# A change to a kernel

A Trainium2 kernel in raw Bass. Each change is traced through the code before it is run; then its result is given, and at the end why.

## The inputs

From the reference program:

~~~python
D_MODEL = 1024
BATCH = 1
SEQ = 256
DEPTH = 2
MEM_LEN = 256
CONV_CH = D_MODEL // 4
CONV_WIDTH = 31
CONV_PAD = (CONV_WIDTH - 1) // 2
DIFF_HEADS = 4
DIFF_W = D_MODEL // 2
DIFF_DV = DIFF_W // DIFF_HEADS
DIFF_DH = DIFF_DV // 2
DIFF_QK_W = DIFF_HEADS * 2 * DIFF_DH
MEM_HEADS = 4
MEM_W = D_MODEL // 4
MEM_DH = MEM_W // MEM_HEADS
MIX_W = CONV_CH + DIFF_W + MEM_W
IN_W = 2 * CONV_CH + 2 * DIFF_QK_W + DIFF_W + MEM_W
D_FF = 4 * D_MODEL
N_BUCKETS = 32
MAX_DISTANCE = 128
Q_BLOCK = 128
ALPHA = (2.0 * DEPTH) ** 0.25
BETA = (8.0 * DEPTH) ** -0.25
LN_EPS = 1e-5
DEPTH_2 = 1
CHUNK = 64
EPS = 1e-6
ATTN_HEADS = 16
HEAD_DIM = 64
Q_RANK = 256
KV_RANK = 128
IDX_HEADS = 16
IDX_DIM = 64
TOPK_MAX = 256
NUM_BUCKETS = 32
D_INNER = 2 * D_MODEL
SSD_HEADDIM = 64
SSD_HEADS = D_INNER // SSD_HEADDIM
SSD_GROUPS = 8
D_STATE = 128
CONV_W = 4
CONV_DIM = D_INNER + 2 * SSD_GROUPS * D_STATE
D_FF_2 = -(-8 * D_MODEL // (3 * 256)) * 256
IN_COLS = int(sum(IN_SIZES))
def setup_inputs(seed=0):
    out = dict(first_inputs(seed))
    for name, value in second_inputs(seed + 1).items():
        if name != "x":
            out[name + "_2"] = value
    return out
def setup_inputs(seed=0):
    import zlib
    import numpy as np
    out = dict(_drawn_inputs(seed))
    spreads = {}
    factors = {'conv_b': 7.12,
     'conv_ln_g': 8.0,
     'conv_ln_b': 8.0,
     'lambda_q1': 3.715,
     'lambda_k1': 3.048,
     'lambda_q2': 4.105,
     'lambda_k2': 4.213,
     'diff_norm_g': 8.0,
     'post_norm_mix_2': 3.797,
     'pre_norm_ffn_2': 2.833,
     'post_norm_ffn_2': 4.113,
     'q_norm_2': 5.859,
     'kv_norm_2': 8.0,
     'rel_bias_2': 4.253,
     'kidx_norm_2': 6.589,
     'conv_b_2': 8.0,
     'd_skip_2': 3.568,
     'ssd_norm_2': 4.002}
    for name, (base, spread) in spreads.items():
        noise = np.random.default_rng([zlib.crc32(name.encode()), seed]).standard_normal(out[name].shape)
        drawn = base * np.exp(spread * noise) if base else spread * noise
        out[name] = __import__('jax').numpy.asarray(drawn.astype(out[name].dtype))
    for name, factor in factors.items():
        out[name] = (out[name] * factor).astype(out[name].dtype)
    return out
~~~

## The kernel

This version passes the check below. Parts that the changes do not touch are left out, as marked.

~~~python
from contextlib import ExitStack
import numpy as np
import concourse.bass as bass
from concourse import mybir
ALU = mybir.AluOpType
ACT = mybir.ActivationFunctionType
F32 = mybir.dt.float32
I32 = mybir.dt.int32
X = mybir.AxisListType.X
P = 128
T = 256
TT = T // P
D = 1024
DC = D // P
DEPTH = 2
# ... lines 16 to 22 left out
RING = 3
ACCS = 4
UCOLS = 512
UROWS = 8
LAYER_UNITS = 30
# ... lines 28 to 30 left out
H, Q = T // 2, UCOLS // 2
UP_UNITS, DOWN_UNITS = FF // UCOLS, 2 * (FF // (UROWS * P))
FFN_UNITS = UP_UNITS + DOWN_UNITS
GROUPS = UP_UNITS + 2
# ... lines 35 to 68 left out
SSD_HEADS = 32
SSD_GROUPS = 8
# ... lines 71 to 76 left out
KEPT = 384
# ... lines 78 to 90 left out
    units += [[("w_ffn_in_2", 0, 8, c, 256, 0), ("w_ffn_in_2", 0, 8, FF2 + c, 256, 256)] for c in range(0, FF2, 256)]
    units += [[("w_ffn_out_2", k, min(8, FC2 - k), c, UCOLS, 0)] for c in range(0, D, UCOLS) for k in range(0, FC2, 8)]
    return units
BLOCK_UNITS = block_units()
EARLY_BIAS = 3
BIAS_END = (2, 4, 6, 12, 14, 16, 18, 20)
# ... lines 97 to 103 stand in the diff
            continue
        depth = {"w_o_ssd_2": 2 * DC, "w_ffn_out_2": FC2}.get(name, DC)
        tail.append((n, group, kn // 2, k0 == 0, k0 + kn == depth))
# ... lines 107 to 116 stand in the diff
    return sum(not unit[4] for unit in TAIL[:n])
def arrived(n):
    before = 16 * DEPTH * LAYER_UNITS // RING
    return before + 16 * sum(len(BLOCK_UNITS[m]) for m in range(n % RING, n + 1, RING))
class Steps:
    def __init__(self, engine, semaphore):
# ... lines 123 to 131 left out
def build(nc, a, out, stop=None):
    with ExitStack() as ctx:
        def sb(name, shape, dt=F32):
            return ctx.enter_context(nc.sbuf_tensor(name, shape, dt))
        def sem(name):
            return ctx.enter_context(nc.semaphore(name))
        ring = sb("ring", [P, RING, UROWS, UCOLS])
# ... lines 139 to 147 left out
        ysq = sb("ysq", [P, DC, T])
        st = sb("st", [P, 2, T])
        stw = sb("stw", [P, 2, T])
        hid = sb("hid", [P, FC, T])
        big = sb("big", [P, 32, T])
# ... lines 153 to 186 left out
        kvn = sb("kvn", [P, T])
# ... lines 188 to 194 left out
        dtp = sb("dtp", [P, TT, SSD_HEADS])
        da = sb("da", [P, TT, SSD_HEADS])
        acum = sb("acum", [P, TT, SSD_HEADS])
        acumT = work[0:SSD_HEADS, 13, :]
        acum_rows = [[pre[:, 0, :, 0:T], pre[:, 1, :, 0:T]], [adm[:, :, :], upad[:, :, 0:T]]]
# ... lines 200 to 202 left out
        latsq = [big[:, 22:24, :], big[:, 24:26, :]]
        latr = [big[:, 26:28, :], big[:, 28:29, :]]
        isc, iwork = big[:, 12:14, :], big[:, 14:16, :]
        relu2 = work[:, 0:8, :].rearrange("p (a b) t -> p a b t", a=4)
        bias2 = hid[:, :, :].rearrange("p (t h) s -> p t h s", t=TT)
        xtok2 = hid[:, 0:16, :].rearrange("p a b -> p (a b)").rearrange("p (t d) -> p t d", t=TT)
# ... lines 209 to 214 stand in the diff
        ztmp = work[:, 0:4, :].rearrange("p (a b) t -> p a b t", a=2)
        hid2 = big[:, 0:FC2, :]
        otok = hid[:, 16:24, :].rearrange("p a b -> p (a b)").rearrange("p (t d) -> p t d", t=TT)
        mod = sb("mod", [P, DEPTH, 24])
        silc = sb("silc", [P, 2, DC])
        ada_rows = pre[:, :, :, :].rearrange("p a b c -> p (a b c)")[:, 0:2 * UCOLS].rearrange("p (i n) -> p i n", i=2)
# ... lines 221 to 223 left out
        prow = ysq[:, 0:3, :].rearrange("p a (b c) -> p (a b) c", c=P)
# ... lines 225 to 240 left out
        acc = [ctx.enter_context(nc.psum_tensor(f"acc{i}", [P, 2, T], F32)) for i in range(ACCS)]
        scr = [ctx.enter_context(nc.psum_tensor(f"scr{i}", [P, 2, T], F32)) for i in range(2)]
        ptb = ctx.enter_context(nc.psum_tensor("ptb", [P, 4, P], F32))
        pvw = ctx.enter_context(nc.psum_tensor("pvw", [P, 4, P], F32))
        pvb = pvw[:, 0:2, :]
        pv_z = pvw[:, :, :].rearrange("p (h a) b -> p h (a b)", h=2)
# ... lines 247 to 251 left out
        out_bank = [[acc[OUT_BANKS[2 * t + i]][:, :, :].rearrange("p a b -> p (a b)") for i in range(2)] for t in range(TT)]
        back_low, back_high = scr[0][:, :, :].rearrange("p a b -> p (a b)"), ptb[:, :, :].rearrange("p a b -> p (a b)")
# ... lines 254 to 263 left out
        sz = [b.rearrange("p a t -> p (a t)").rearrange("p (k t) -> p k t", t=H) for b in (
# ... lines 265 to 295 left out
        mem_half_in, dve_begun, pe_begun, act_begun, coef_ready = map(sem, (
            "mem_half_in", "dve_begun", "pe_begun", "act_begun", "coef_ready"))
        dve_stats = sem("dve_stats")
        consts_in, x_in, mem_in, small_in, bias_out, bias_in = map(sem, (
            "consts_in", "x_in", "mem_in", "small_in", "bias_out", "bias_in"))
        loaded = [sem(f"loaded{i}") for i in range(RING)]
        used = sem("used")
        filled = sem("filled")
# ... lines 304 to 315 left out
        conv_done, cstat, csub, csq_ready, cnorm, cexp = map(sem, (
            "conv_done", "cstat", "csub", "csq_ready", "cnorm", "cexp"))
        y_ready, rstd_ready, yn_ready = map(sem, ("y_ready", "rstd_ready", "yn_ready"))
        out_ready, stored = sem("out_ready"), sem("stored")
        xb_ready, tok_full, mean_ready, tok_rstd, nmr_ready = map(sem, ("xb_ready", "tok_full", "mean_ready", "tok_rstd", "nmr_ready"))
        ytok_low, ytok_high, back_low_full, back_high_full, xlow_ready, xhigh_ready = map(sem, (
            "ytok_low", "ytok_high", "back_low_full", "back_high_full", "xlow_ready", "xhigh_ready"))
        rows_in, xaff_ready, mean2_ready, tok2_rstd, nmr2_ready = map(sem, (
            "rows_in", "xaff_ready", "mean2_ready", "tok2_rstd", "nmr2_ready"))
        ytok2_low, ytok2_high, back2_low_full, back2_high_full, x2low_ready, x2high_ready = map(sem, (
            "ytok2_low", "ytok2_high", "back2_low_full", "back2_high_full", "x2low_ready", "x2high_ready"))
        t_ready, t_free, sx_ready, sh_ready = map(sem, ("t_ready", "t_free", "sx_ready", "sh_ready"))
        ma_full, mb_full, mc_full, mz_full = map(sem, ("ma_full", "mb_full", "mc_full", "mz_full"))
        ma_free, mb_free, mc_free, mz_free = map(sem, ("ma_free", "mb_free", "mc_free", "mz_free"))
        c_step, relu_done = sem("c_step"), sem("relu_done")
        gains_ready, gains_out, gains_in = map(sem, ("gains_ready", "gains_out", "gains_in"))
        ygain_ready = sem("ygain_ready")
        gate_done, mix_step, ms_full, ms_ln = map(sem, ("gate_done", "mix_step", "ms_full", "ms_ln"))
        pos_in, consts2_in = sem("pos_in"), sem("consts2_in")
        xsq_sum = sem("xsq_sum")
        xsq_ready, h2_ready, lat_act, lat_ready = map(sem, ("xsq_ready", "h2_ready", "lat_act", "lat_ready"))
        blk_ready, step_ready = sem("blk_ready"), sem("step_ready")
        i_full, relu_ready, relu_used = map(sem, ("i_full", "relu_ready", "relu_used"))
        pre_used, silu_done = sem("pre_used"), sem("silu_done")
        dt_act, dt_dve = sem("dt_act"), sem("dt_dve")
# ... lines 341 to 346 stand in the diff
        zsum_ready, ada_scaled, sattn_ready = sem("zsum_ready"), sem("ada_scaled"), sem("sattn_ready")
        xn_low, xn_high, turn_full, h2_low, h2_high = map(sem, (
            "xn_low", "xn_high", "turn_full", "h2_low", "h2_high"))
        rowsq_ready, rowsum_ready, rowr_ready, xsqt_ready, xsum_ready, rx_ready = map(sem, (
            "rowsq_ready", "rowsum_ready", "rowr_ready", "xsqt_ready", "xsum_ready", "rx_ready"))
        units = layer_units()
# ... lines 353 to 357 left out
        def _(sp):
            sp.sem_inc(used, RING)
            def slot_free(m):
                before = m - RING
                if before % LAYER_UNITS in ADA_AT and before < DEPTH * LAYER_UNITS:
                    sp.wait_ge(ada_summed, len(ADA_AT) * (before // LAYER_UNITS) + ADA_AT.index(before % LAYER_UNITS) + 1)
                else:
                    sp.wait_ge(used, RING + freed_by_pe(before + 1))
            def layer_unit(l, n):
                name, k0, kn, c0, cn = units[n]
                s = n % RING
                if l or n >= RING:
# ... lines 370 to 372 left out
                sp.dma_start(ring[:, s, 0:kn, 0:cn], src.rearrange("o (k p) n -> p (o k) n", p=P)).then_inc(loaded[s], 16)
# ... lines 374 to 376 left out
            for k0, kn, arrived_part in ((0, 2, mem_quarter_in), (2, 2, mem_half_in), (4, 4, loaded[0])):
                src = a["w_mem_kv"][0, k0 * P:(k0 + kn) * P, :]
                sp.dma_start(ring[:, 0, k0:k0 + kn, :], src.rearrange("(k p) n -> p k n", p=P)).then_inc(arrived_part, 16)
# ... lines 380 to 398 left out
            for n, parts in enumerate(BLOCK_UNITS):
# ... lines 400 to 402 left out
                for name, k0, kn, c0, cn, at_col in parts:
# ... lines 404 to 408 left out
                    dst = ring[:, s, 0:kn, at_col:at_col + cn] if cn <= UCOLS else flat[:, 0:kn * cn].rearrange("p (k n) -> p k n", n=cn)
# ... lines 410 to 416 left out
        def _(pool):
# ... lines 418 to 442 left out
            for l in range(DEPTH):
# ... lines 444 to 458 left out
                for q in range(4):
# ... lines 460 to 462 left out
                    base = 16 * l + 4 * q
# ... lines 464 to 517 left out
        def _(act):
# ... lines 519 to 532 left out
            def full():
                act.wait_ge(filled, bank[0] + 1)
                bank[0] += 1
                return acc[(bank[0] - 1) % ACCS]
# ... lines 537 to 557 left out
            for j in range(4):
                b = full()
                for i in range(2):
                    c = 2 * j + i
                    ins = act.activation(x[:, c, :], b[:, i, :], ACT.Identity, scale=pcol[:, 2, c:c + 1],
                                         bias=pcol[:, 2, 8 + c:9 + c])
# ... lines 564 to 579 left out
            def output_back(i):
                act.wait_ge(o_full, l * STEPS + i + 1)
                h, t = i // 2, i % 2
                dst = mixed[:, 2 + h, t * P:(t + 1) * P]
# ... lines 584 to 598 left out
            for l in range(DEPTH):
                bank[0] = 0
                def full():
                    act.wait_ge(filled, l * LAYER_ACCS + HEAD_ACCS + bank[0] + 1)
                    bank[0] += 1
                    return acc[(bank[0] - 1) % ACCS]
# ... lines 605 to 639 left out
                for k in range(STEPS + 2):
                    slot(k)
                    if k in (0, 3):
                        pair = k // 3
# ... lines 644 to 656 left out
                    if k in (5, 7):
                        pair = (k - 5) // 2
# ... lines 659 to 668 left out
                    if k == 9:
                        act.wait_ge(cnorm, l + 1)
                        for i in range(2):
                            ins = act.activation(ca[:, i, :], cy[:, i, :], ACT.Identity, scale=pc[:, 20 + i:21 + i],
                                                 bias=pc[:, 22 + i:23 + i])
# ... lines 674 to 676 left out
                for t in range(TT):
# ... lines 678 to 684 left out
                    for c in range(4):
                        act.activation(x[:, c, t * P:(t + 1) * P], back_low[:, c * P:(c + 1) * P], ACT.Identity,
                                       scale=pc[:, 32 + c:33 + c], bias=pc[:, 40 + c:41 + c]).then_inc(xlow_ready, 1)
# ... lines 688 to 723 left out
                for t in range(TT):
                    act.wait_ge(back2_low_full, TT * l + t + 1)
                    for c in range(4):
                        act.activation(x[:, c, t * P:(t + 1) * P], back2[t][0][:, c * P:(c + 1) * P], ACT.Identity,
                                       scale=pc[:, 48 + c:49 + c], bias=pc[:, 56 + c:57 + c]).then_inc(x2low_ready, 1)
# ... lines 729 to 732 left out
            def copied(dst, src, func=ACT.Copy, **more):
                act.activation(dst, src, func, **more).then_inc(drained, 1)
# ... lines 735 to 741 left out
            def bias_back(ci):
                dst = bias2.rearrange("p t h (g s) -> p t s g h", g=4)
# ... lines 744 to 746 left out
            def modulated(first, gain, shift):
                for c in range(DC):
                    act.wait_ge(yn_ready, first + c // 2 + 1)
                    act.activation(y[:, c, :], y[:, c, :], ACT.Identity, scale=mcol[:, gain, c:c + 1],
                                   bias=mod2[:, shift + c:shift + c + 1]).then_inc(h2_ready, 1)
# ... lines 752 to 792 left out
            def index_relu(p):
                act.wait_ge(i_full, p + 1)
                for m in range(2):
# ... lines 796 to 798 left out
                    act.activation(relu2[:, n % 4], scr[m][:, :, :], ACT.Relu).then_inc(relu_ready, 1)
# ... lines 800 to 803 left out
            act.activation(dte[:, :, :], dte[:, :, :], ACT.Ln, bias=1.0).then_inc(dt_act, 1)
            for j in range(8):
                copied(q2[:, 2 * j:2 * j + 2, :], full()[:, :, :])
                index_relu(j)
            def output_back2(i):
                act.wait_ge(o_full, DEPTH * STEPS + i + 1)
                t, j = i // 8, i % 8
                act.activation(q2[:, 2 * j:2 * j + 2, t * P:(t + 1) * P], pvb[:, :, :], ACT.Copy).then_inc(o_drained, 1)
# ... lines 812 to 818 left out
            for b2 in range(16):
# ... lines 820 to 822 left out
                if b2 == 15:
                    copied(acum[:, :, :], full()[:, :, 0:SSD_HEADS])
                b = full()
                if b2 >= 2:
                    act.wait_ge(pre_used, b2 - 1)
                copied(pre[:, b2 % 2, :, TAPS2 - 1:], b[:, :, :])
            for j in range(4):
                act.activation(ysq[:, 2 * j:2 * j + 2, :], full()[:, :, :], ACT.Copy, scale=0.5).then_inc(drained, 1)
            copied(acumT, full()[0:SSD_HEADS, 0, :])
# ... lines 832 to 834 left out
            for u in range(2):
                k = u - 2
                act.wait_ge(ma_full, TAIL_G + k + 1)
                act.wait_ge(mz_free, TAIL_G + k + 1)
                act.activation(attn_quads[:, 6:8, :], acc[2 * ((k + 1) % 2)][:, :, :], ACT.Copy).then_inc(ma_free, 1)
            for t in range(TT):
                for j in range(4):
                    act.activation(xtok2[:, t, 512 * j:512 * j + 512], full()[:, :, :].rearrange("p a b -> p (a b)"), ACT.Copy)\
                       .then_inc(drained, 3 if t and j == 3 else 1)
# ... lines 844 to 865 stand in the diff
                act.activation(quads[:, 6:8, :], acc[2 * ((k + 1) % 2)][:, :, :], ACT.Copy).then_inc(ma_free, 1)
            def combined(k):
                act.wait_ge(mz_free, TAIL_G + k + 2)
            def silu_z(k):
                combined(k)
                if k >= 2:
                    act.wait_ge(zy_ready, k - 1)
                for i, half in enumerate((slice(0, H), slice(H, T))):
                    act.activation(z4[:, k % 2, :, half], quads[:, 4 * i:4 * i + 2, :].rearrange("p s (a t) -> p (s a) t", t=H), ACT.Silu)\
                       .then_inc(gate_done, 1)
            def square_z(k):
                act.wait_ge(zy_ready, k + 1)
                act.activation(hid[:, 4 * k:4 * k + 4, :], ys[:, 4 * k:4 * k + 4, :], ACT.Square).then_inc(zsq_ready, 1)
            def token_square(n, k, h, t, i, step, count):
# ... lines 880 to 884 left out
            first_bank2(G_Z)
            silu_z(0)
            for k in range(1, 4):
                first_bank2(G_Z + k)
# ... lines 889 to 892 left out
            first_bank2(G_SSD)
            inverse_rms2(2, 4.0, 4 * RMS_EPS)
            first_bank2(G_SSD + 1)
            def tile_rstd(t, total, total_ready, out_ap, out_sem, before=0):
                act.wait_ge(total_ready, before + t + 1)
                steps.link(act.activation(out_ap[:, t:t + 1], total[:, t:t + 1], ACT.Ln, scale=1.0 / D, bias=RMS_EPS))
                act.activation(out_ap[:, t:t + 1], out_ap[:, t:t + 1], ACT.Exp, scale=-0.5).then_inc(out_sem, 1)
            for t in range(TT):
# ... lines 901 to 916 left out
                act.activation(xn[:, t, 0, :], otok_h[:, t, 0, :], ACT.Copy, scale=rx[:, t:t + 1]).then_inc(xn_low, 1)
                for j in range(2):
                    act.wait_ge(turn_full, 4 + 4 * t + j + 1)
                    for i in range(2):
                        c = 2 * j + i
                        act.activation(y[:, c, t * P:(t + 1) * P], turn_banks[j][:, i, t * P:(t + 1) * P], ACT.Identity, scale=mcol[:, 1, c:c + 1],
                                       bias=mod2[:, 24 + c:25 + c]).then_inc(h2_low, 1)
# ... lines 924 to 945 left out
        def _(dve):
            steps = Steps(dve, dve_seq)
            tt, ts, stt = dve.tensor_tensor, dve.tensor_scalar, dve.scalar_tensor_tensor
# ... lines 949 to 974 left out
            def logits(i):
                dve.wait_ge(s_full, l * STEPS + i + 1)
                if i < DIFF_STEPS:
                    bias = bias1[:, i:i + 1, :].broadcast_to([P, 2, T])
# ... lines 979 to 1039 left out
            def weight_sums(u):
                n = FFN_AT[u]
                w, t, base = ring[:, n % RING], tsum[u % 2], 4 * (FFN_UNITS * l + u)
                b11, b12, b21, b22 = w[:, 0:4, 0:Q], w[:, 0:4, Q:], w[:, 4:8, 0:Q], w[:, 4:8, Q:]
# ... lines 1044 to 1064 left out
            def combine(g, top_done=None):
                s = 1 - g % 2
                before = GROUPS * l + g
# ... lines 1068 to 1098 left out
            for i in range(2):
                half = slice(64 * i, 64 * i + 64)
# ... lines 1101 to 1229 left out
            def bank_out(n):
                dve.wait_ge(drained, DONE + n)
            def times_rstd(dst, src, count):
                dve.wait_ge(rstd_ready, count)
                for j in range(4):
                    pair = slice(2 * j, 2 * j + 2)
# ... lines 1236 to 1334 left out
            def combine2(k, c11, c12, c21, c22, flat=quads):
                s, before = (k + 1) % 2, TAIL_G + k
                dve.wait_ge(ma_free, before + 3)
                dve.wait_ge(mb_full, before + 1)
                tt(c11, flat[:, 6, :].rearrange("p (a t) -> p a t", t=H), acc[2 * s + 1][:, 0, :].rearrange("p (a t) -> p a t", t=H), ALU.add)
                tt(flat[:, 1, :], flat[:, 6, :], acc[2 * s + 1][:, 1, :], ALU.add).then_inc(mb_free, 1)
                dve.wait_ge(mb_free, before + 3)
                dve.wait_ge(mc_full, before + 1)
                tt(flat[:, 2:4, :], flat[:, 1:2, :].broadcast_to([P, 2, T]), scr[s][:, :, :], ALU.add).then_inc(c_step, 1)
                dve.wait_ge(c_step, 2 * before + 1)
                tt(c22, flat[:, 2, :].rearrange("p (a t) -> p a t", t=H), scr[s][:, 1, :].rearrange("p (a t) -> p a t", t=H), ALU.add)\
                    .then_inc(mc_free, 1)
                tt(c12, flat[:, 3, :].rearrange("p (a t) -> p a t", t=H), flat[:, 7, :].rearrange("p (a t) -> p a t", t=H), ALU.add)\
                    .then_inc(c_step, 1)
            def combine2_last(k, c21, flat=quads):
                dve.wait_ge(mz_full, TAIL_G + k + 1)
                tt(c21, flat[:, 2, :].rearrange("p (a t) -> p a t", t=H), pv_z[:, 0, :].rearrange("p (a t) -> p a t", t=H), ALU.add)\
                    .then_inc(mz_free, 1)
            def attn_sums(u):
                n, t, base = ATTN_OUT + u, attn_t[u], ATTN_T + 4 * u
                w = ring[:, n % RING]
                b11, b12, b21, b22 = w[:, 0:4, 0:Q], w[:, 0:4, Q:], w[:, 4:8, 0:Q], w[:, 4:8, Q:]
                dve.wait_ge(loaded[n % RING], arrived(n))
                tt(t[:, 0], b12, b11, ALU.subtract).then_inc(t_ready, 1)
                tt(b12, b22, b12, ALU.subtract).then_inc(t_ready, 1)
                dve.wait_ge(t_ready, base + 1)
                tt(t[:, 1], b22, t[:, 0], ALU.subtract).then_inc(t_ready, 1)
                dve.wait_ge(t_ready, base + 3)
                tt(t[:, 2], b21, t[:, 1], ALU.subtract).then_inc(t_ready, 1)
            attn_sums(0)
            conv2(15)
            bank_out(55)
            a11, a12, a21, a22 = ysq[:, 0:4, 0:H], ysq[:, 4:8, 0:H], ysq[:, 0:4, H:T], ysq[:, 4:8, H:T]
            tt(sattn[:, 0], a21, a22, ALU.add).then_inc(sattn_ready, 1)
            tt(sattn[:, 2], a11, a21, ALU.subtract).then_inc(sattn_ready, 1)
            dve.wait_ge(sattn_ready, 1)
            tt(sattn[:, 1], sattn[:, 0], a11, ALU.subtract).then_inc(sattn_ready, 1)
            dve.wait_ge(sattn_ready, 3)
            tt(sattn[:, 3], a12, sattn[:, 1], ALU.subtract).then_inc(sattn_ready, 1)
            attn_sums(1)
            for u in range(2):
                k, c = u - 2, 4 * u
                dve.wait_ge(mz_free, TAIL_G + k + 1)
# ... lines 1378 to 1424 stand in the diff
                n, k, kn, first, last = TAIL[m]
                w, base = ring[:, n % RING], TAIL_T + 4 * m
                b11, b12, b21, b22 = w[:, 0:kn, 0:Q], w[:, 0:kn, Q:], w[:, kn:2 * kn, 0:Q], w[:, kn:2 * kn, Q:]
                dve.wait_ge(loaded[n % RING], arrived(n))
                if m >= 2 and not TAIL[m - 2][4]:
                    dve.wait_ge(t_free, DEPTH * (DOWN_UNITS - 2) + long_units_before(m - 1))
                tt(t[:, 0, 0:kn], b12, b11, ALU.subtract).then_inc(t_ready, 1)
                tt(b12, b22, b12, ALU.subtract).then_inc(t_ready, 1)
                dve.wait_ge(t_ready, base + 1)
                tt(t[:, 1, 0:kn], b22, t[:, 0, 0:kn], ALU.subtract).then_inc(t_ready, 1)
                dve.wait_ge(t_ready, base + 3)
                tt(t[:, 2, 0:kn], b21, t[:, 1, 0:kn], ALU.subtract).then_inc(t_ready, 1)
# ... lines 1437 to 1440 left out
            def low_tokens(k, c11, c12):
                s, before = (k + 1) % 2, TAIL_G + k
                dve.wait_ge(ma_free, before + 3)
                dve.wait_ge(mb_full, before + 1)
                tt(c11, quads[:, 6, :].rearrange("p (a t) -> p a t", a=2), acc[2 * s + 1][:, 0, :].rearrange("p (a t) -> p a t", a=2), ALU.add)
                tt(quads[:, 2, :], quads[:, 6, :], acc[2 * s + 1][:, 1, :], ALU.add).then_inc(mb_free, 1)
                dve.wait_ge(mb_free, before + 3)
                dve.wait_ge(mc_full, before + 1)
                tt(quads[:, 3, :], quads[:, 2, :], scr[s][:, 1, :], ALU.add).then_inc(c_step, 1)
                dve.wait_ge(c_step, 2 * before + 1)
                tt(c12, quads[:, 3, :].rearrange("p (a t) -> p a t", a=2), quads[:, 7, :].rearrange("p (a t) -> p a t", a=2), ALU.add)\
                    .then_inc(c_step, 1)
            def high_tokens(k, c21, c22):
                s, before = (k + 1) % 2, TAIL_G + k
                dve.wait_ge(mz_full, before + 1)
                steps.link(tt(quads[:, 2, :], quads[:, 2, :], pv_z[:, 1, :], ALU.add))
                tt(c22, quads[:, 2, :].rearrange("p (a t) -> p a t", a=2), scr[s][:, 1, :].rearrange("p (a t) -> p a t", a=2), ALU.add)\
                    .then_inc(mc_free, 1)
                tt(c21, quads[:, 2, :].rearrange("p (a t) -> p a t", a=2), pv_z[:, 0, :].rearrange("p (a t) -> p a t", a=2), ALU.add)\
                    .then_inc(mz_free, 1)
            def down_quarter(t, i):
                return ydown[:, t, 1, 256 * i:256 * i + 256].rearrange("p (a t) -> p a t", a=2)
            def combine2_tokens(k, h, which):
                s, before = (k + 1) % 2, TAIL_G + k
                flat = quads[:, :, :]
                dve.wait_ge(ma_free, before + 3)
                dve.wait_ge(mb_full, before + 1)
# ... lines 1468 to 1485 left out
            def gained(k):
                dve.wait_ge(zsq_ready, k + 1)
                for c in range(4 * k, 4 * k + 4):
                    ts(ys[:, c, :], ys[:, c, :], pcol[:, 2, 99 + c:100 + c], None, ALU.mult).then_inc(gy_ready, 1)
            unit_sums(0, tail_t[0])
            for k in range(4):
# ... lines 1492 to 1498 left out
                combine2_quad(G_Z + k)
                combine2_last(G_Z + k, in_quad(4))
# ... lines 1501 to 1504 left out
            dve.wait_ge(sh_ready, 40)
            a11, a12, a21, a22 = ys[:, 8:12, 0:H], ys[:, 12:16, 0:H], ys[:, 8:12, H:T], ys[:, 12:16, H:T]
            tt(sys_[1][:, 0], a21, a22, ALU.add).then_inc(sh_ready, 1)
            dve.wait_ge(sh_ready, 41)
            tt(a21, a11, a21, ALU.subtract).then_inc(sh_ready, 1)
            tt(sys_[1][:, 1], sys_[1][:, 0], a11, ALU.subtract).then_inc(sh_ready, 1)
            dve.wait_ge(sh_ready, 43)
            tt(sys_[1][:, 2], a12, sys_[1][:, 1], ALU.subtract).then_inc(sh_ready, 1)
            unit_sums(5, tail_t[1])
            def mixed_half(h, i):
                c, half, v = 4 * h, slice(i * H, i * H + H), quads[:, 4 * i:4 * i + 2, :].rearrange("p s (a t) -> p (s a) t", t=H)
                n = 2 * h + i
                tt(v, v, sgb[:, c:c + 4, half], ALU.mult).then_inc(mix_step, 1)
                dve.wait_ge(mix_step, n + 1)
                tt(mix2[:, c:c + 4, half], v, ya[:, c:c + 4, half], ALU.add).then_inc(mix2_ready, 1)
# ... lines 1520 to 1523 left out
                tt(hid[:, 0:width, :], hid[:, 0:width, :], hid[:, width:2 * width, :], ALU.add).then_inc(zsum_ready, 1)
            combine2_quad(G_SSD)
            combine2_last(G_SSD, in_quad(4))
            unit_sums(7, tail_t[1])
            dve.wait_ge(rstd_ready, 2)
            for j in range(4):
# ... lines 1530 to 1536 stand in the diff
            dve.wait_ge(mix2_ready, 2)
            low_tokens(G_SSD + 1, in_quad(0), in_quad(1))
            dve.wait_ge(c_step, 2 * (TAIL_G + G_SSD + 1) + 2)
            mixed_half(1, 0)
            high_tokens(G_SSD + 1, in_quad(4), in_quad(5))
            dve.wait_ge(mc_free, TAIL_G + G_SSD + 4)
            dve.wait_ge(mz_free, TAIL_G + G_SSD + 3)
            mixed_half(1, 1)
            def token_sums3(base, src, dst):
                a11, a12, a21, a22 = src[:, 0:4, 0:H], src[:, 4:8, 0:H], src[:, 0:4, H:T], src[:, 4:8, H:T]
                tt(dst[:, 0], a21, a22, ALU.add).then_inc(sx_ready, 1)
                tt(dst[:, 2], a11, a21, ALU.subtract).then_inc(sx_ready, 1)
                dve.wait_ge(sx_ready, base + 1)
                tt(dst[:, 1], dst[:, 0], a11, ALU.subtract).then_inc(sx_ready, 1)
                dve.wait_ge(sx_ready, base + 3)
                tt(dst[:, 3], a12, dst[:, 1], ALU.subtract).then_inc(sx_ready, 1)
            for t in range(TT):
# ... lines 1554 to 1563 left out
                for h in range(2):
                    dve.wait_ge(ygain_ready, 2 * t + h + 1)
                    stt(otok_h[:, t, h, :], ymix[:, t, h, :], rmix[:, t:t + 1], xtok_h[:, t, h, :], ALU.mult, ALU.add).then_inc(xres_ready, 1)
# ... lines 1567 to 1569 left out
                ts(xn[:, t, 1, :], otok_h[:, t, 1, :], rx[:, t:t + 1], None, ALU.mult).then_inc(xn_high, 1)
# ... lines 1571 to 1620 left out
        def _(pe):
            bank = [0]
            units_done = [0]
            to_release = [0]
# ... lines 1625 to 1739 left out
            def product(w, a, dst, first, last, written=None, tokens=False):
                kn = a.shape[1]
                if tokens:
                    for k in range(kn):
                        ins = mm(dst, a[:, k, :], w[:, k, :], first and k == 0, last and k == kn - 1)
                    return ins
                for i in range(2):
                    for k in range(kn):
                        if written is not None and i == 0:
                            pe.wait_ge(written[0], written[1] + k + 1)
                        ins = mm(dst[:, i * P:(i + 1) * P], w[:, k, i * P:(i + 1) * P], a[:, k, :],
                                 first and i == 0 and k == 0, last and k == kn - 1)
                return ins
# ... lines 1753 to 1811 left out
            for l in range(DEPTH):
# ... lines 1813 to 1815 left out
                def free_bank():
                    pe.wait_ge(drained, done + bank[0] + 1)
                    bank[0] += 1
                    return acc[(bank[0] - 1) % ACCS]
                def ready(n):
                    pe.wait_ge(drained, done + ACCS + n)
                def next_unit():
                    n = units_done[0]
                    pe.wait_ge(loaded[n % RING], 16 * (LAYER_UNITS // RING * l + n // RING + 1))
                    units_done[0] += 1
                    return ring[:, n % RING]
                def features(w, tiles, moving, written=None):
                    for j in range(0, len(tiles), 2):
                        b = free_bank()
                        for i, c in enumerate(tiles[j:j + 2]):
                            for k in range(DC):
                                if written is not None and j == 0 and i == 0:
                                    pe.wait_ge(written[0], written[1] + k + 1)
                                ins = mm(b[:, i, :], w[:, k, c * P:(c + 1) * P], moving[:, k, :], k == 0, k == DC - 1)
                        ins.then_inc(filled, 1)
# ... lines 1836 to 2008 left out
            def next_unit():
                n = units_done[0]
                pe.wait_ge(loaded[n % RING], arrived(n))
                units_done[0] += 1
                return ring[:, n % RING]
# ... lines 2014 to 2119 left out
            for b2 in range(16):
# ... lines 2121 to 2129 left out
                for i in range(2):
# ... lines 2131 to 2143 left out
                    if i:
                        ins.then_inc(filled, 1)
                if b2 % 2:
                    to_release[0] += 1
            w = next_unit().rearrange("p k n -> p (k n)")
            pe.wait_ge(o_drained, DEPTH * STEPS + STEPS2 + 1)
            for j in range(4):
                b = free_bank()
                for h in range(4 * j, 4 * j + 4):
                    half = 64 * (h % 2)
                    ins = mm(b[half:half + 64, h // 2 % 2, :], w[:, 64 * h:64 * h + 64], q2[:, h, :], True, True)
                ins.then_inc(filled, 1)
            to_release[0] += 1
            ready(50)
            b = free_bank()
            for i in range(TT):
                ins = mm(b[0:SSD_HEADS, 0, i * P:(i + 1) * P], acum[:, i, :], ident[:, :], True, True)
            ins.then_inc(filled, 1)
            ready(55)
            for u in range(2):
                w = next_unit()
                k = u - 2
                for order in ((usual,) if u else (("m1",), opening[1:])):
                    seven(w, attn_t[u], ATTN_T + 4 * u, TAIL_G + k, (k + 1) % 2, pv_z[:, 0, :], True, True, ysq[:, 0:4, 0:H], ysq[:, 4:8, 0:H],
                          ysq[:, 4:8, H:T], [sattn[:, i] for i in range(4)], sattn_ready, 0, order, True, True)
                    ready(56)
                to_release[0] += 1
            pe.wait_ge(ma_free, TAIL_G + 2)
            pe.wait_ge(mb_free, TAIL_G + 2)
            pe.wait_ge(silu_done, 4)
            for t in range(TT):
                for j in range(4):
                    b = free_bank()
# ... lines 2177 to 2179 left out
                    ins.then_inc(filled, 3 if t and j == 3 else 1)
            bank[0] += 2
            def decay_products(g):
                if g >= 1:
                    pe.wait_ge(cb_free, g)
                flat = ptb[:, :, :].rearrange("p a b -> p (a b)")
# ... lines 2186 to 2210 stand in the diff
                assert units_done[0] == n
                w = next_unit()
                seven(w, t, TAIL_T + 4 * m, TAIL_G + k, (k + 1) % 2, pv_z[:, 0, :], first, first, a11, a12, a22, s_of, s_sem, s_base, order,
# ... lines 2214 to 2223 stand in the diff
                    m, c = 4 + 2 * h + q, 8 * q
                    pe.wait_ge(gy_ready, c + 8)
                    tail_unit(m, tail_t[m % 2], ys[:, c:c + 4, 0:H], ys[:, c + 4:c + 8, 0:H], ys[:, c + 4:c + 8, H:T],
                              [sys_[q][:, 0], sys_[q][:, 1], ys[:, c:c + 4, H:T], sys_[q][:, 2]], sh_ready, 36 + 4 * q, usual,
                              m7_dst=pv_z[:, 1, :] if h else None)
                if h == 0:
                    mean_squares2(zsum_ready, 2, 2, hid, 2, which=3)
            w_mix = [next_unit(), next_unit()]
# ... lines 2232 to 2249 left out
            to_release[0] += 1
# ... lines 2251 to 2253 left out
            to_release[0] += 1
            def ffn_unit(j, w, order):
                m = 8 + j
                n, k, kn, first, last = TAIL[m]
                seven(w, ffn_t[j % 2], TAIL_T + 4 * m, TAIL_G + k, (k + 1) % 2, pv_z[:, 0, :], True, True, y[:, 0:4, 0:H], y[:, 4:8, 0:H],
                      y[:, 4:8, H:T], [sx[:, i] for i in range(4)], sx_ready, 4 * DEPTH, order, True, True, a22_ready=(h2_high, 8))
            w_in = [next_unit()]
# ... lines 2261 to 2283 left out
def constants():
    rel = np.arange(-(T - 1), T + 1)
    half, exact = 16, 8
# ... lines 2287 to 2312 left out
    group = np.arange(P)[:, None, None] // 32 == np.arange(4)[None, :, None]
# ... lines 2314 to 2328 left out
~~~

## The check

Each version is built for the chip and then run in the instruction-level simulator with its race detector on. The run must end, and the outputs must be finite and agree with the reference within bounds. A version can fail by a data race, a semaphore race, a deadlock, NaN or inf, wrong values, a read of memory that it has not written, or a refusal by the build. The simulator fills memory that was never written with NaN and refuses most reads of bytes that still belong to an earlier tile. The race detector takes semaphore waits and drains, with what follows from them, as order. Queue order serves between TensorE's matmuls and transposes, except in the row-tile case below; on another engine it does not order a compute instruction's write after an earlier compute instruction's read, whatever the distance. It also counts as data races, when nothing orders them, two engines on one PSUM bank and 32-partition quadrant, reads included; two matmuls from different row tiles of one tiling mode into one bank and quadrant; and two Pool instructions in which different Q7 cores both read or both write the same 16 partitions, the cores being counted from each operand's start partition. A wait on an engine's compute instruction covers its earlier compute instructions. Most reads of SBUF or PSUM bytes last written under another tensor's name are refused, padding included.

## Change 1, to the kernel above

~~~diff
--- before.py
+++ after.py
@@ -97,7 +97,7 @@
 def tail_units():
     names = [parts[0][0] for parts in BLOCK_UNITS]
     first_z = names.index("w_o_ssd_2") - INNER // UCOLS
-    tail, group = [], 0
+    tail, group = [], 4
     for n in range(first_z, len(BLOCK_UNITS)):
         name, k0, kn = BLOCK_UNITS[n][0][:3]
         if name == "w_out_2":
@@ -107,10 +107,12 @@
         group += k0 + kn == depth
     return tail
 TAIL = tail_units()
-G_Z, G_SSD, G_IN, G_DOWN = 0, 4, 6, 17
+G_GATE, G_Z, G_SSD, G_IN, G_DOWN = 0, 4, 8, 10, 21
 ATTN_OUT = [parts[0][0] for parts in BLOCK_UNITS].index("w_o_attn_2")
 ATTN_T = 4 * DEPTH * FFN_UNITS
-TAIL_T = ATTN_T + 8
+GATE_T = ATTN_T + 8
+TAIL_T = GATE_T + 16
+GATE_IN = ATTN_OUT + 2
 TAIL_G = DEPTH * GROUPS + 2
 assert TAIL[-1][1] == G_DOWN + 1
 def long_units_before(n):
@@ -209,6 +211,7 @@
         ys = hid[:, 16:32, :]
         q2, qi2 = mid[:, 0:16, :], mid[:, 16:24, :]
         sgb, gtmp, ya, yb = mid[:, 0:8, :], mid[:, 8:12, :], mid[:, 16:24, :], mid[:, 8:16, :]
+        gate_first, gate_pair, gate_one = ysq[:, 6:8, :], stw[:, :, :], kvn[:, :]
         cbm = mid[:, 12:15, :].rearrange("p a b -> p (a b)").rearrange("p (i l) -> p i l", i=2)
         dec = ysq[:, 0:6, :].rearrange("p a b -> p (a b)").rearrange("p (i l) -> p i l", i=4)
         mat = work[:, 0:12, :].rearrange("p a b -> p (a b)").rearrange("p (u i l) -> p u i l", u=2, i=4)
@@ -341,6 +344,8 @@
         acum_in = [[sem(f"acum_in{i}{u}") for u in range(2)] for i in range(2)]
         cb_full, cb_free, acum_out, d_ready, dexp_ready, m_ready = map(sem, (
             "cb_full", "cb_free", "acum_out", "d_ready", "dexp_ready", "m_ready"))
+        gate_m1, gate_m2, tanh_done, ssd_full, ys_copied, xtok_scaled = map(sem, (
+            "gate_m1", "gate_m2", "tanh_done", "ssd_full", "ys_copied", "xtok_scaled"))
         gate_used, ys_ready, zy_ready, zsq_ready, gy_ready, mix2_ready = map(sem, (
             "gate_used", "ys_ready", "zy_ready", "zsq_ready", "gy_ready", "mix2_ready"))
         xres_ready, hf_ready = sem("xres_ready"), sem("hf_ready")
@@ -844,22 +849,35 @@
             bank[0] += 2
             act.preload_act_table_set("exp_and_others")
             def decays(g):
+                if g:
+                    act.wait_ge(m_ready, 2 * g)
+                for u in range(2):
+                    rows = acum_rows[g % 2][u]
+                    act.wait_ge(acum_in[g % 2][u], 16 * (g // 2 + 1))
+                    for m in range(2):
+                        h = 4 * g + 2 * u + m
+                        act.activation(dec[:, 2 * u + m, 0:T], rows[:, m, :], ACT.Relu, scale=-1.0, bias=acum[:, 0, h:h + 1])
+                        ins = act.activation(dec[:, 2 * u + m, T:KEPT], rows[:, m, P:T], ACT.Relu, scale=-1.0, bias=acum[:, 1, h:h + 1])
+                    ins.then_inc(d_ready, 1)
                 for u in range(2):
                     act.wait_ge(d_ready, 2 * g + u + 1)
-                    act.activation(dec[:, 2 * u:2 * u + 2, :], dec[:, 2 * u:2 * u + 2, :], ACT.Exp).then_inc(dexp_ready, 1)
+                    act.activation(dec[:, 2 * u:2 * u + 2, :], dec[:, 2 * u:2 * u + 2, :], ACT.Exp, scale=-1.0).then_inc(dexp_ready, 1)
+            def ssd_copy(g):
+                act.wait_ge(ssd_full, g + 1)
+                act.activation(ys[:, 2 * g:2 * g + 2, :], scr[0][:, :, :], ACT.Copy).then_inc(ys_copied, 1)
             decays(0)
-            for g in range(SSD_GROUPS):
-                b = full()
-                if g < 4:
-                    copied(sgb[:, 2 * g:2 * g + 2, :], b[:, :, :], ACT.Tanh, scale=0.5)
-                else:
-                    j = g - 4
-                    if j >= 2:
-                        act.wait_ge(gate_used, j - 1)
-                    copied(gtmp[:, 2 * (j % 2):2 * (j % 2) + 2, :], b[:, :, :], ACT.Tanh, scale=0.5)
-                if g + 1 < SSD_GROUPS:
-                    decays(g + 1)
-                copied(ys[:, 2 * g:2 * g + 2, :], full()[:, :, :])
+            for u in range(4):
+                decays(2 * u + 1)
+                act.wait_ge(ma_full, TAIL_G + G_GATE + u + 1)
+                act.wait_ge(mz_free, TAIL_G + G_GATE + u + 1)
+                act.activation(gate_first, acc[2 * ((u + 1) % 2)][:, :, :], ACT.Copy).then_inc(ma_free, 1)
+                ssd_copy(2 * u)
+                if u < 3:
+                    decays(2 * u + 2)
+                gates = sgb[:, 4 * u:4 * u + 4, :] if u < 2 else gtmp
+                act.wait_ge(mz_free, TAIL_G + G_GATE + u + 2)
+                act.activation(gates, gates, ACT.Tanh, scale=0.5).then_inc(tanh_done, 1)
+                ssd_copy(2 * u + 1)
             def first_bank2(k):
                 act.wait_ge(ma_full, TAIL_G + k + 1)
                 act.wait_ge(mz_free, TAIL_G + k + 1)
@@ -1378,47 +1396,74 @@
                 combine2(k, ya[:, c:c + 2, 0:H], ya[:, c + 2:c + 4, 0:H], ya[:, c:c + 2, H:T], ya[:, c + 2:c + 4, H:T], attn_quads)
                 combine2_last(k, ya[:, c:c + 2, H:T], attn_quads)
             bank_out(50)
-            def differences(g):
+            for t in range(TT):
+                for j in range(4):
+                    bank_out(57 + 4 * t + j)
+                    part = xtok2[:, t, 512 * j:512 * j + 512].rearrange("p (h d) -> p h d", d=64)
+                    tt(part, part, dtp[:, t, 8 * j:8 * j + 8].unsqueeze(2).broadcast_to([P, 8, 64]), ALU.mult).then_inc(xtok_scaled, 1)
+            def matrices(g):
                 dve.wait_ge(cb_full, g + 1)
                 tt(cbm[:, g % 2, :], ptb[:, :, :].rearrange("p a b -> p (a b)")[:, 0:KEPT], tri[:, :], ALU.mult).then_inc(cb_free, 1)
-                for u in range(2):
-                    rows = acum_rows[g % 2][u]
-                    dve.wait_ge(acum_in[g % 2][u], 16 * (g // 2 + 1))
-                    for m in range(2):
-                        h = 4 * g + 2 * u + m
-                        ts(dec[:, 2 * u + m, 0:T], rows[:, m, :], acum[:, 0, h:h + 1], 0.0, ALU.subtract, ALU.min)
-                        ins = ts(dec[:, 2 * u + m, T:KEPT], rows[:, m, P:T], acum[:, 1, h:h + 1], 0.0, ALU.subtract, ALU.min)
-                    ins.then_inc(d_ready, 1)
-            def matrices(g):
                 dve.wait_ge(cb_free, g + 1)
+                if g >= 2:
+                    dve.wait_ge(ssd_full, g - 1)
                 for u in range(2):
                     dve.wait_ge(dexp_ready, 2 * g + u + 1)
-                    for m in range(2):
-                        q = 2 * u + m
-                        h = 4 * g + q
-                        stt(mat[:, g % 2, q, 0:T], dec[:, q, 0:T], dtp[:, 0, h:h + 1], cbm[:, g % 2, 0:T], ALU.mult, ALU.mult)
-                        ins = stt(mat[:, g % 2, q, T:KEPT], dec[:, q, T:KEPT], dtp[:, 1, h:h + 1], cbm[:, g % 2, T:KEPT],
-                                  ALU.mult, ALU.mult)
-                    ins.then_inc(m_ready, 1)
-            differences(0)
-            matrices(0)
-            for g in range(SSD_GROUPS):
-                if g + 1 < SSD_GROUPS:
-                    dve.wait_ge(m_ready, 2 * g + 2)
-                    differences(g + 1)
-                if g >= 4:
-                    bank_out(66 + 2 * g + 1)
-                    pair = slice(2 * (g - 4), 2 * (g - 4) + 2)
-                    stt(ya[:, pair, :], gtmp[:, 2 * (g % 2):2 * (g % 2) + 2, :], 1.0, ya[:, pair, :], ALU.add, ALU.mult).then_inc(gate_used, 1)
-                if g + 1 < SSD_GROUPS:
-                    matrices(g + 1)
-                bank_out(66 + 2 * g + 2)
+                    tt(mat[:, g % 2, 2 * u:2 * u + 2, :], dec[:, 2 * u:2 * u + 2, :], cbm[:, g % 2:g % 2 + 1, :].broadcast_to([P, 2, KEPT]), ALU.mult)\
+                        .then_inc(m_ready, 1)
+            def gate_sums(u):
+                n, base = GATE_IN + u, GATE_T + 4 * u
+                w = ring[:, n % RING]
+                b11, b12, b21, b22 = w[:, 0:4, 0:Q], w[:, 0:4, Q:], w[:, 4:8, 0:Q], w[:, 4:8, Q:]
+                dve.wait_ge(loaded[n % RING], arrived(n))
+                dve.wait_ge(gate_m1, u + 1)
+                tt(b11, b12, b11, ALU.subtract).then_inc(t_ready, 1)
+                dve.wait_ge(t_ready, base + 1)
+                tt(b12, b22, b12, ALU.subtract).then_inc(t_ready, 1)
+                dve.wait_ge(t_ready, base + 2)
+                dve.wait_ge(ma_full, TAIL_G + G_GATE + u + 1)
+                tt(b22, b22, b11, ALU.subtract).then_inc(t_ready, 1)
+                dve.wait_ge(t_ready, base + 3)
+                dve.wait_ge(gate_m2, u + 1)
+                tt(b21, b21, b22, ALU.subtract).then_inc(t_ready, 1)
+            def gate_combine(u):
+                k, s = G_GATE + u, (u + 1) % 2
+                before = TAIL_G + k
+                dst = sgb[:, 4 * u:4 * u + 4, :] if u < 2 else gtmp
+                by_tile = lambda ap: ap.rearrange("p (a t) -> p a t", t=H)
+                dve.wait_ge(ma_free, before + 3)
+                dve.wait_ge(mb_full, before + 1)
+                tt(dst[:, 0:2, 0:H], by_tile(gate_first[:, 0, :]), by_tile(acc[2 * s + 1][:, 0, :]), ALU.add)
+                tt(gate_one, gate_first[:, 0, :], acc[2 * s + 1][:, 1, :], ALU.add).then_inc(mb_free, 1)
+                dve.wait_ge(mb_free, before + 3)
+                dve.wait_ge(mc_full, before + 1)
+                tt(gate_pair, gate_one.unsqueeze(1).broadcast_to([P, 2, T]), scr[1][:, :, :], ALU.add).then_inc(c_step, 1)
+                dve.wait_ge(c_step, 2 * before + 1)
+                tt(dst[:, 2:4, H:T], by_tile(gate_pair[:, 0, :]), by_tile(scr[1][:, 1, :]), ALU.add).then_inc(mc_free, 1)
+                tt(dst[:, 2:4, 0:H], by_tile(gate_pair[:, 1, :]), by_tile(gate_first[:, 1, :]), ALU.add).then_inc(c_step, 1)
+                dve.wait_ge(mz_full, before + 1)
+                tt(dst[:, 0:2, H:T], by_tile(gate_pair[:, 0, :]), by_tile(pv_z[:, 0, :]), ALU.add).then_inc(mz_free, 1)
+            def ssd_skip(g):
+                dve.wait_ge(ys_copied, g + 1)
                 for i in range(2):
                     c = 2 * g + i
                     ins = stt(ys[:, c, :], xbc[:, c, :], dskip[:, c:c + 1], ys[:, c, :], ALU.mult, ALU.add)
                     if i == 0:
                         steps.mark(ins)
                 ins.then_inc(ys_ready, 1)
+            matrices(0)
+            for u in range(4):
+                gate_sums(u)
+                matrices(2 * u + 1)
+                ssd_skip(2 * u)
+                gate_combine(u)
+                if u < 3:
+                    matrices(2 * u + 2)
+                ssd_skip(2 * u + 1)
+                if u >= 2:
+                    dve.wait_ge(tanh_done, u + 1)
+                    half = slice(4 * (u - 2), 4 * (u - 2) + 4)
+                    stt(ya[:, half, :], gtmp, 1.0, ya[:, half, :], ALU.add, ALU.mult).then_inc(gate_used, 1)
             steps.sync()
             dve.wait_ge(ys_ready, SSD_GROUPS)
             def unit_sums(m, t):
@@ -1530,7 +1575,7 @@
                 pair = slice(2 * j, 2 * j + 2)
                 steps.mark(stt(sgb[:, pair, :], sgb[:, pair, :], 1.0, over(stw[:, 1, :], 2), ALU.add, ALU.mult))
             steps.sync()
-            dve.wait_ge(gate_used, 4)
+            dve.wait_ge(gate_used, 2)
             dve.wait_ge(mz_free, TAIL_G + G_SSD + 2)
             mixed_half(0, 0)
             mixed_half(0, 1)
@@ -2186,25 +2231,46 @@
                 mm(flat[:, 0:T], xbc[:, 16 + g, 0:P], xbc[:, 24 + g, :], True, True)
                 mm(flat[:, T:KEPT], xbc[:, 16 + g, P:T], xbc[:, 24 + g, P:T], True, True).then_inc(cb_full, 1)
             decay_products(0)
-            for g in range(SSD_GROUPS):
-                if g % 2 == 0:
-                    w = next_unit()
-                features(w, [2 * (g % 2), 2 * (g % 2) + 1], y)
-                if g % 2:
-                    to_release[0] += 1
-                if g + 1 < SSD_GROUPS:
-                    decay_products(g + 1)
+            def ssd_output(g):
                 pe.wait_ge(m_ready, 2 * g + 2)
                 if g == 0:
-                    ready(66)
-                b = free_bank()
+                    pe.wait_ge(xtok_scaled, 8)
+                if g:
+                    pe.wait_ge(ys_copied, g)
+                b = scr[0]
                 for q in range(0, 4, 2):
                     halves = [(slice(64 * i, 64 * i + 64), q + i, 4 * g + q + i) for i in range(2)]
                     for half, i, h in halves:
                         mm(b[half, q // 2, :], xtok2[:, 0, 64 * h:64 * h + 64], mat[:, g % 2, i, 0:T], True, False)
                     for half, i, h in halves:
                         ins = mm(b[half, q // 2, P:T], xtok2[:, 1, 64 * h:64 * h + 64], mat[:, g % 2, i, T:KEPT], False, True)
-                ins.then_inc(filled, 1)
+                ins.then_inc(ssd_full, 1)
+            pe.wait_ge(sh_ready, 36)
+            ready(66)
+            for u in range(4):
+                w, s, group = next_unit(), (u + 1) % 2, TAIL_G + G_GATE + u
+                b11, b12, b21, b22 = w[:, 0:4, 0:Q], w[:, 0:4, Q:], w[:, 4:8, 0:Q], w[:, 4:8, Q:]
+                pe.wait_ge(ma_free, group + 1)
+                product(b11, y[:, 0:4, 0:H], acc[2 * s][:, 0, :], True, True).then_inc(gate_m1, 1)
+                product(b22, sz[3], acc[2 * s][:, 1, :], False, True).then_inc(ma_full, 1)
+                pe.wait_ge(mb_free, group + 1)
+                product(b21, y[:, 4:8, 0:H], acc[2 * s + 1][:, 0, :], True, True).then_inc(gate_m2, 1)
+                pe.wait_ge(mc_free, group + 2)
+                pe.wait_ge(t_ready, GATE_T + 4 * u + 1)
+                product(b11, sz[0], scr[1][:, 1, :], True, True)
+                decay_products(2 * u + 1)
+                ssd_output(2 * u)
+                pe.wait_ge(t_ready, GATE_T + 4 * u + 2)
+                product(b12, sz[2], scr[1][:, 0, :], False, True).then_inc(mc_full, 1)
+                pe.wait_ge(t_ready, GATE_T + 4 * u + 3)
+                product(b22, sz[1], acc[2 * s + 1][:, 1, :], False, True).then_inc(mb_full, 1)
+                pe.wait_ge(t_ready, GATE_T + 4 * u + 4)
+                pe.wait_ge(mz_free, group + 1)
+                product(b21, y[:, 4:8, H:T], pv_z[:, 0, :], True, True).then_inc(mz_full, 1)
+                to_release[0] += 1
+                if u < 3:
+                    decay_products(2 * u + 2)
+                ssd_output(2 * u + 1)
             def tail_unit(m, t, a11, a12, a22, s_of, s_sem, s_base, order, written=(None, None), a22_ready=None, tokens=False,
                           m7_dst=None):
                 n, k, kn, first, last = TAIL[m]
@@ -2214,10 +2280,10 @@
                       first, last, written, a22_ready, tokens, m7_dst)
                 to_release[0] += 1
             pe.wait_ge(cb_free, SSD_GROUPS)
-            ready(81)
+            pe.wait_ge(mc_free, TAIL_G + G_Z + 2)
             for m in range(4):
                 if m == 1:
-                    ready(82)
+                    pe.wait_ge(ys_copied, SSD_GROUPS)
                 tail_unit(m, tail_t[m % 2], y[:, 0:4, 0:H], y[:, 4:8, 0:H], y[:, 4:8, H:T], sz, sh_ready, 32, usual)
             for h in range(2):
                 for q in range(2):
~~~

### Trace

1. The hunks in order.
- `tail_units`: `group` starts at 4.
- Constants: `G_GATE` 0 and `G_Z, G_SSD, G_IN, G_DOWN` = 4, 8, 10, 21; `GATE_T` = `ATTN_T + 8`, `TAIL_T` 16 later, `GATE_IN` = `ATTN_OUT + 2`.
- Views: `gate_first` = ysq 6:8, `gate_pair` = stw, `gate_one` = kvn.
- Six new semaphores.
- ScalarE: Relu and Exp in `decays`, `ssd_copy`, copies to `gate_first`, tanh in place.
- VectorE: xtok2 scaled by dtp; `matrices` by tensor_tensor; `gate_sums` in the ring; `gate_combine`; `ssd_skip`.
- `gate_used` target 4 becomes 2.
- TensorE: SSD output into scr[0], seven gate products per unit into acc, scr[1] and pv_z.
- Tail: `ready(81)`/`ready(82)` become waits on `mc_free` and `ys_copied`.

2. Numbering. Four gate groups occupy TAIL_G+0..3, so the first tail group is 4 = G_Z, and the assertion wants 21+1 where 17+1 was right: a shift of 4. t_ready gains 4 per gate unit, 16 in all, which is the TAIL_T shift. The z-unit check `assert units_done[0] == n` still sees four `next_unit` calls.

3. Is the seven-product algebra right? `gate_sums` leaves b11 = T1 = b12-b11, b12 = T3 = b22-b12, b22 = T2 = b22-T1, b21 = T4 = b21-T2. Taking sz in the S1..S4 order of sattn, the products are P1 and P3 (b22·sz[3]) in acc[2s], P2 and P6 (T2·sz[1]) in acc[2s+1], P5 (T1·sz[0]) and P7 (T3·sz[2]) in scr[1], P4 in pv_z. `gate_pair` = (P1+P6)+P7 and (P1+P6)+P5; then c22 adds P5, c12 adds P3, c21 adds P4. The quadrant placement equals the `combine2` call on ya. Correct.

4. Could an in-place ring write beat a read? b11 is overwritten after `gate_m1`; b22 after `ma_full` of this group, which is raised by b22·sz[3]; b21 after `gate_m2`. b12 is read by the first subtract and written after `t_ready, base + 1`. TensorE waits base+1, +2, +3, +4 before T1, T3, T2, T4. The slot is released after all seven products, and base+4 puts every VectorE access before that.

5. PSUM accumulate bits. In each shared bank the first product has first True and the second False, so the second overwrites cleared columns. In scr[1], P5 is started, then ptb and scr[0] are used, then P7 goes in with False; those are other banks, so its bits stay clear. The Trainium skill's PSUM page limits the clearing to one bank. In scr[0], the second head pair's start clears bits only after the first pair's sum is finished.

6. Bank guards. For u=0, s=1: acc[2], acc[3], scr[1]; u=1 takes acc[0], acc[1], scr[1] again. scr[1] is used each time, and `mc_free, group + 2` is the release of group-1 when the count starts at 2, which is the offset that `combine2`'s +3 waits imply for its siblings. scr[0] is guarded by `ys_copied, g`, and at g=0 by the same mc_free wait, which covers attention group -1 with s=0. The first tail group uses scr[1]: TAIL_G+4+2 is gate 3's release. The second uses scr[0]: `ys_copied, SSD_GROUPS`. acc at u=0 follows the xtok drains: `ready(66)`, 63 increments-worth and then 3. Guarded.

7. Do the engines wait in a ring? First trip: VectorE does matrices(0), needing cb_full 1 and dexp 2. gate_sums(0) needs only TensorE's first three products. TensorE then wants T1, cb_free 1, m_ready 2 and xtok_scaled 8, all earlier. ScalarE decays(1) needs m_ready 2; its copy needs ma_full; ssd_copy(0) needs ssd_full 1. matrices(1) needs dexp 4; ssd_skip(0) needs ys_copied 1; gate_combine(0) needs ma_free, mb_full, mc_full and mz_full, none behind a later VectorE item. ssd_output(1) wants m_ready 4 and ys_copied 1.
Middle trip u=1: decays(3) wants m_ready 6 from matrices(2); matrices(3) wants ssd_full 2. At u=2 the stt waits tanh_done 3, which ScalarE issues before ssd_copy(5). Last trip: decays(7) wants m_ready 14 from matrices(6). No cycle.

8. Does gtmp race at u=3? The stt at u=2 reads it, and gate_combine(3) writes it on the same engine; queue order would not serve. gate_sums(3) waits `t_ready, base + 1`, raised by a VectorE instruction after the stt, so the read is covered. The same wait covers gate_one and gate_pair between trips. Tanh at u=2 precedes via tanh_done 3. `gate_used` now gets two increments; the target is 2.

9. Decay arithmetic: relu(acum - row), then exp of its negative, equals exp(min(row - acum, 0)). ScalarE reads back its own Relu after `d_ready`, which it waits for. acum was copied by ScalarE; TensorE waited `ready(50)`, and ScalarE later waited on `filled` for acumT, so that read is ordered. dec is rewritten after m_ready 2g. cbm slot g%2: cb_full g+1 comes from decay_products(g), which TensorE issues after ssd_output(g-2) waited m_ready 2(g-2)+2. mat: ssd_full g-1.

10. dtp moved. Before, row token and head scaled mat; now xtok2[:, t, 64h..] is scaled by dtp[:, t, h], with 8 heads of 64 in each 512-column block. Waits 57..64 match the eight copies, the last jumping to 66. The product is the same, since partitions are source tokens in both operands.

11. New bytes. ysq 6:8 lies outside dec (0:6); its attention readers are closed by `mz_free, TAIL_G + G_GATE + 1`. stw and kvn are written before they are read. Sizes fit: [P,2,T] and [P,T]. Every VectorE sum has at most one PSUM input.

12. Left out: who raises sh_ready 33..36 and where sz lives. TensorE now waits 36 earlier; whether those buffers meet ysq 6:8 or stw cannot be read here. Tail products with base 32 show only that sz exists before the tail.

13. Weighing. No fault appears in the printed lines. The riskiest new access is VectorE rewriting ring weights under TensorE, closed by gate_m1, `ma_full`, gate_m2 and the t_ready chain; sz's hidden placement is the remaining doubt. The forecast is a pass.

Verdict before the run: it passes the check (chance of passing: 77 in 100).

### Result

The version failed with a data race.

~~~text
RaceCondition: Single-core race (core 0)
WRITE(big) without proper synchronization with prior op READ(big) which is Activation instruction #710, but this WRITE is only synchronized with Activation instructions through #709.
Prior Instruction I-1761 : ACT Activation wait:S[mz_free]>=24 out=[dt.float32@work_set:[[3584, 128], [256, 4], [1, 128]]] in=[dt.float32@big_set+6144:[[8192, 128], [1, 512]], 0, 1, 0] func=ActivationFunctionType.Silu  update:S[gate_done]++1
Current Instruction I-4230 : DVE TensorTensor wait:S[mb_full]>=27 out=[dt.float32@big_set+6144:[[8192, 128], [1, 256]]] in=[dt.float32@big_set+7680:[[8192, 128], [1, 256]], dt.float32@acc3_set:[[512, 128], [1, 256]]] op=AluOpType.add 
~~~

## Trying a fix

I-1761 is the Silu in `silu_z(0)`, reading `quads[:, 0:2, :]` in `big`, and waits `mz_free` 24. I-4230 is a VectorE add into `quads[:, 0, :]`; its `mb_full` 27 is `before + 1`, so `before` is 26. With `GROUPS` likely 10, TAIL_G is 22 and I-4230 is `combine2_quad(G_Z)`. `combined(k)` waits TAIL_G+k+2, right for z only while `G_Z` was 0. The change sets it to 4: 24 now marks gate group 0, not z group 0, whose release makes the count 28. The Silu may therefore read before the sums land. The repair must wait for TAIL_G+G_Z+k+2. Adding `G_Z` at the call leaves `combined` taking an absolute group, as left-out callers likely expect. The other printed z calls already carry `G_Z`.

~~~diff
--- before.py
+++ after.py
@@ -886,5 +886,5 @@
                 act.wait_ge(mz_free, TAIL_G + k + 2)
             def silu_z(k):
-                combined(k)
+                combined(G_Z + k)
                 if k >= 2:
                     act.wait_ge(zy_ready, k - 1)
~~~

Each `silu_z(k)` now waits for `mz_free` 28+k, raised by `combine2_last(G_Z + k, ...)` after the other sums of that group, so both halves of `quads` are covered. No cycle appears: `first_bank2(G_Z + k)` supplies `ma_free` before the Silu waits. No count or space changes. The remaining risk is a left-out line that still assumes z groups start at 0, or a `drained` count above 66, hidden behind this race. A pass is likely. Chance of passing: 83 in 100.

The patched version passed the check.

The run confirms that naming the z group's own release removes the reported race and that nothing else in the check objects; the patched version was not run on a chip. It cures the fault and gives up only an early Silu, which the unshifted numbering never allowed. `GROUPS` at 10 and the left-out callers of `combined` were guesses; TAIL_G of 22 also follows from the wait of 24. The body of `combine2_quad` is left out too; that I-4230 is one of its adds is read from the `mb_full` count, the bank `acc3` and the offsets in `big`, which fit group `G_Z`.

## Why change 1 failed

The rule comes from the code: a wait that guards a read must cover the sums of the group whose result is read. While `G_Z` was 0, the bare index in `silu_z` was also the absolute one, and that protected the read. After the shift, `first_bank2(G_Z)` has already waited for 27, so the weaker wait orders nothing. A chip would be harmed too: the Silu could take stale quads (not run).

The trace in hindsight. Step 2 is where the trace stopped short: "so the first tail group is 4 = G_Z" is true, but its consequence was not followed. It checked the assertion, the t_ready shift and the unit count, but visited no ScalarE consumer of the z groups. Those lines are unchanged by the diff but printed: `silu_z(0)` stands right after `first_bank2(G_Z)`, one call bare and the other absolute. Putting numbers into both wait targets would have shown the fault.

Step 7 walked the engines only through the four gate trips, and Step 6 followed the tail only for TensorE's banks. Step 13's "No fault appears in the printed lines" is therefore false, and the ring rewrite that it ranked riskiest was not the weak place. The recounts in Steps 8 and 10 hold.

To carry over. When a base constant that was 0 becomes nonzero, list every call that passes an index into a wait on that numbering, including unchanged lines, and put the numbers into each wait target.
